# A change to a kernel

A Trainium2 kernel in raw Bass. Each change is traced through the code before it is run; then its result is given, and at the end why.

## The inputs

From the reference program:

~~~python
D_MODEL = 1024
BATCH = 1
SEQ = 1024
DEPTH = 1
DEC_BATCH = 8
DEC_SEQ = 1
PAST_LEN = 4096
PAGE_SIZE = 128
N_GROUPS = 4
W_GRP = D_MODEL // N_GROUPS
HEAD_DIM = 64
H_A = W_GRP // HEAD_DIM
H_C = W_GRP // HEAD_DIM
H_M = 4
HEAD_DIM_M = W_GRP // H_M
G_B = 4
GB_DIM = W_GRP // G_B
CHUNK = 128
QBLK = 128
C_PAIRS = ((128, 1), (512, 4), (2048, 16))
C_WIN = 2048
N_MEM = 256
N_BUCKETS = 32
MAX_DIST = 2048
CONV_W = 3
D_FF = ((8 * D_MODEL // 3 + 127) // 128) * 128
FORGET_BIAS_MEAN = 2.0
EPS = 1e-6
NEG = -1e30
PROJ_WIDTHS = (W_GRP, W_GRP, W_GRP, H_A, W_GRP, W_GRP, W_GRP, W_GRP, W_GRP, W_GRP)
D_IN = sum(PROJ_WIDTHS)
kernel_name = 'hybrid_fox_sgu_dilated_mem_decoder_step'
_drawn_inputs = setup_inputs
def setup_inputs(seed: int = 0) -> dict:
    key = jax.random.key(seed)
    ks = iter(jax.random.split(key, 40))
    def nrm(shape, scale=1.0):
        return scale * jax.random.normal(next(ks), shape, jnp.float32)
    n_pages = PAST_LEN // PAGE_SIZE
    n_used = DEC_BATCH * n_pages
    n_pool = n_used + (n_used + 3) // 4
    cw = min(C_WIN, PAST_LEN)
    page_table = jax.random.permutation(next(ks), n_pool)[:n_used].reshape(DEC_BATCH, n_pages).astype(jnp.int32)
    return {
        'x_prompt': nrm((BATCH, SEQ, D_MODEL)),
        'x_sample': nrm((DEC_BATCH, DEC_SEQ, D_MODEL)),
        'mem_prompt': nrm((BATCH, N_MEM, D_MODEL)),
        'cache_a_k': nrm((DEPTH, n_pool, PAGE_SIZE, H_A, HEAD_DIM)),
        'cache_a_v': nrm((DEPTH, n_pool, PAGE_SIZE, H_A, HEAD_DIM)),
        'cache_a_logf': jax.nn.log_sigmoid(FORGET_BIAS_MEAN + nrm((DEPTH, n_pool, PAGE_SIZE, H_A))),
        'cache_c_k': nrm((DEPTH, DEC_BATCH, cw, H_C, HEAD_DIM)),
        'cache_c_v': nrm((DEPTH, DEC_BATCH, cw, H_C, HEAD_DIM)),
        'cache_mem_k': nrm((DEPTH, DEC_BATCH, N_MEM, H_M, HEAD_DIM_M)),
        'cache_mem_v': nrm((DEPTH, DEC_BATCH, N_MEM, H_M, HEAD_DIM_M)),
        'state_ffn_conv': nrm((DEPTH, DEC_BATCH, CONV_W - 1, 2 * D_FF)),
        'page_table': page_table,
        'norm_mix': 1.0 + nrm((DEPTH, D_MODEL), 0.02),
        'w_in': nrm((DEPTH, D_MODEL, D_IN), D_MODEL ** -0.5),
        'b_forget': FORGET_BIAS_MEAN + nrm((DEPTH, H_A), 0.5),
        'qk_gain': 1.0 + nrm((DEPTH, 6, HEAD_DIM), 0.02),
        'w_spatial': nrm((DEPTH, G_B, CHUNK, CHUNK), CHUNK ** -0.5),
        'b_spatial': 1.0 + nrm((DEPTH, G_B, CHUNK), 0.1),
        'rel_bias': nrm((N_BUCKETS, H_C), 0.1),
        'norm_mem': 1.0 + nrm((DEPTH, D_MODEL), 0.02),
        'w_mem_kv': nrm((DEPTH, D_MODEL, 2 * W_GRP), D_MODEL ** -0.5),
        'norm_out': 1.0 + nrm((DEPTH, D_MODEL), 0.02),
        'w_out': nrm((DEPTH, D_MODEL, D_MODEL), D_MODEL ** -0.5),
        'norm_ffn': 1.0 + nrm((DEPTH, D_MODEL), 0.02),
        'w_up': nrm((DEPTH, D_MODEL, 2 * D_FF), D_MODEL ** -0.5),
        'conv_w': nrm((DEPTH, CONV_W, 2 * D_FF), CONV_W ** -0.5),
        'conv_b': nrm((DEPTH, 2 * D_FF), 0.02),
        'w_down': nrm((DEPTH, D_FF, D_MODEL), D_FF ** -0.5),
    }
def setup_inputs(seed=0):
    import zlib
    import numpy as np
    out = dict(_drawn_inputs(seed))
    spreads = {}
    factors = {'norm_mix': 2.825,
     'norm_mem': 2.837,
     'norm_out': 3.573,
     'norm_ffn': 2.936,
     'conv_b': 5.106}
    for name, (base, spread) in spreads.items():
        noise = np.random.default_rng([zlib.crc32(name.encode()), seed]).standard_normal(out[name].shape)
        drawn = base * np.exp(spread * noise) if base else spread * noise
        out[name] = jnp.asarray(drawn.astype(out[name].dtype))
    for name, factor in factors.items():
        out[name] = (out[name] * factor).astype(out[name].dtype)
    return out
~~~

## The kernel

This version passes the check below. Parts that the changes do not touch are left out, as marked.

~~~python
import math
import numpy as np
import concourse.bass as bass
from concourse import mybir
from concourse.alu_op_type import AluOpType as ALU
from contextlib import ExitStack
P = 128
DM, SEQ, NSAMP, NMEM = 1024, 1024, 8, 256
COLS = NSAMP + SEQ
KC = DM // P
NT = SEQ // P
WG, HD, NH = 256, 64, 4
# ... lines 13 to 15 left out
PAGES, PSZ, NPOOL = 32, 128, 320
# ... lines 17 to 21 left out
BLK = [(0, 512), (512, 260), (772, 512), (1284, 512), (1796, 512)]
ATT, DIL, MEMG = 0, 1, 2
# ... lines 24 to 72 left out
def build(nc, t):
# ... lines 74 to 78 left out
    with ctx:
# ... lines 80 to 125 left out
        NW = 12
        whi, o = at("whi", [P, NW, 512], f32r, o); wlo, o = at("wlo", [P, NW, 512], f32r, o)
        wst, o = at("wst", [P, 4, 512], f32, o)
# ... lines 129 to 147 left out
        vst, o2 = at("vst", [P, 2, NT, 2 * HD + 2], f32, o2)
# ... lines 149 to 186 left out
        XP = {0: 0, 3: 1, 4: 2, 1: 3, 5: 4, 6: 5, 2: 6, 7: 7}
# ... lines 188 to 265 left out
        def S(name):
            if name not in sems:
                sems[name] = ctx.enter_context(nc.semaphore(name))
            return sems[name]
        units = [(5, 0), (5, 1)] + [(b, tt) for b in range(5) for tt in ["S"] + list(range(NT))]
        UI = {k: i for i, k in enumerate(units)}
        NU = len(units)
        prompt_no = {}
        for k in units:
            if k[1] != "S":
                prompt_no[k] = len(prompt_no)
        bank = {k: (6 if k[1] == "S" else (prompt_no[k] + 2 * (k[0] in (2, 3, 4))) % 4) for k in units}
        WID = [w for _, w in BLK] + [512]
        NORM = {0: (0, 8, 0), 3: (0, 8, 2), 4: (256, 4, 4), 5: (0, 4, 5)}
        COPY = {1: (0, 256), 4: (0, 256), 5: (256, 256)}
        norm_units = [k for k in units if k[0] in NORM]
        NI = {k: i for i, k in enumerate(norm_units)}
# ... lines 283 to 288 stand in the diff
            return NSAMP if k[1] == "S" else P
        def xwhere(i):
            c0, w = ((516, NMEM), (0, 516), (516, 516))[i // 8]
# ... lines 292 to 298 left out
        POS = {5: 0, 0: 1, 1: 2, 2: 3, 3: 4, 4: 5}
        WAT = [WID[b] for b in (5, 0, 1, 2, 3, 4)]
        def prev_in_bank(k):
            same = [m for m in units[:UI[k]] if bank[m] == bank[k]]
# ... lines 303 to 305 left out
        def zdst(k):
# ... lines 307 to 309 left out
            return zo[:, prompt_no[k] % 4, :]
        def chunk_turns():
            turns = {u: [] for u in range(-1, NU)}
            for b in range(1, 5):
                for kc in range(KC):
                    turns[UI[(b - 1, kc if kc < 4 else 7)]].append(POS[b] * KC + kc)
            return turns
        CT = chunk_turns()
        CT_load = {u: [q + 4 for q in CT[u] if q + 4 < 6 * KC] for u in range(NU)}
        n_out = {0: 2, 1: 1, 2: 1, 3: 2, 4: 2, 5: 2}
        NKP = 48
        k_room = {u: 0.0 for u in range(NU)}
        for u_, (b_, t_) in enumerate(units):
# ... lines 323 to 325 left out
        K_AT = {u: [] for u in range(NU)}
        acc_, n_ = 0.0, 0
        for u_ in range(NU):
            acc_ += k_room[u_]
            while n_ < NKP and acc_ * NKP >= (n_ + 1) * sum(k_room.values()) * 0.999:
                K_AT[u_].append(n_)
                n_ += 1
        assert n_ == NKP
        BIAS_PART = {units[units.index((0, 5)) + 1 + q]: q for q in range(4)}
        K_ASK = {u: [n + 4 for n in K_AT.get(u - 1, ()) if n + 4 < NKP] for u in range(NU)}
        NKA = NSAMP * PAGES // 4
# ... lines 337 to 339 left out
        o_ka = t["o_ka"]; o_va = t["o_va"]; o_kc = t["o_kc"]; o_vc = t["o_vc"]; o_mk = t["o_mk"]; o_mv = t["o_mv"]
        def load_pages(sp, pool, seq, group, slot, pages=range(4), dst=ring, sem="ring_ld"):
# ... lines 342 to 354 left out
        CROWS = [128, 96, 96]
        cm = [(DIL, c, b0) for b0 in (0, 4) for c in range(3)] + [(MEMG, c, b0) for b0 in (0, 4) for c in range(2)]
        NCM = len(cm)
        def cm_load(sp, dst, i, sem, key):
            g, c, b0 = cm[i]
            if g == DIL:
                src = ck_rows(t["cache_c_" + key], c, b0)
                n = CROWS[c]
            else:
                src = t["cache_mem_" + key][0, b0:b0 + 4, c * P:(c + 1) * P].rearrange("b r h e -> r b (h e)")
                n = P
            sp.dma_start(dst[0:n], src).then_inc(sem, 16)
        HEADS = [(ATT, hh) for hh in range(NH)] + [(MEMG, 0), (MEMG, 2)] + [(DIL, hh) for hh in range(NH)]
        PAIR = [0, 0, 1, 1, 2, 3, 4, 4, 5, 5]
        PAIR_GROUP = [ATT, ATT, MEMG, MEMG, DIL, DIL]
        STEPS = len(HEADS) * NT
# ... lines 371 to 377 left out
        p_no = {x: n + 1 for n, x in enumerate(PROD)}
# ... lines 379 to 385 left out
        g_end = {d: max(n for n in range(NG) if d in GRAN[n][0]) for d in range(KC)}
        XT = [7, 6, 5, 4, 3, 2, 1, 0, "S"]
        SX = {0: 0, 2: 1, 3: 2, 1: 3}
# ... lines 389 to 395 stand in the diff
            return HEADS[H][0] != MEMG
        def prep_piece(H, s):
            if H + 1 >= len(HEADS):
# ... lines 399 to 404 left out
        def qtile(g):
            H, s = divmod(g, NT)
            return s if not two(H) else ALTERNATE_0[s] if H == 0 else ALTERNATE[s] if H + 1 < len(HEADS) else NT - 1 - s
        big_to = [0]
        for g_ in range(STEPS):
            big_to.append(big_to[-1] + (nblk(g_) > 4))
        FIRST = {"k0": 4, "k1": 5, "q1": 6, "q0": 7}
        prep_list = [(H, p) for H in range(len(HEADS)) for p in ((PREP_TWO if two(H) else PREP_MEM).values() if H else FIRST)]
        PN = {k: i + 1 for i, k in enumerate(prep_list)}
        def pbank(H, piece):
            return FIRST[piece] if H == 0 else 7 if (H, piece) == (1, "k0") else 3
        NVA = NSAMP * PAGES // 4
        NV = NVA + NCM
        def vset(k):
            if k < NVA:
                return k // 8, k % 8 == 0, k % 8 == 7
            i = k - NVA
# ... lines 422 to 428 stand in the diff
            [C0 + (k - VM) * 25 // (NV - VM) for k in range(VM, NV)]
        for k_ in range(32, NVA):
            v_step[k_] = max(v_step[k_], M0 + 6)
        V_AT = {}
        for k_, g_ in enumerate(v_step):
            V_AT.setdefault(g_, []).append(k_)
        def v_total(k):
            return 16 * (k // 4 + 1)
        def k_total(n):
            return 64 * (n // 4 + 1) if n < NKA else 64 * (NKA // 4) + 16 * ((n - NKA) // 4 + 1)
        SET_END = {}
# ... lines 440 to 449 stand in the diff
        def _(sp):
            sp.dma_start(prm_a[:, :], t["prm"][:, 0:PR["gain"][1]]).then_inc(S("prm_ld"), 16)
            def w_load(q):
                b, kc = divmod(q, KC)
                b -= 1
                src = t["w_in"][0, kc * P:(kc + 1) * P, BLK[b][0]:BLK[b][0] + WID[b]] if b >= 0 else \
# ... lines 456 to 458 left out
                sp.dma_start(wst[:, q % 4, 0:WID[b]], src).then_inc(S(f"stage_ld{q % 4}"), 16)
# ... lines 460 to 476 left out
            def outputs(k):
                b, tt = k
                n = prompt_no[k]
                z = zo[:, n % 4, :]
                r = slice(tt * P, (tt + 1) * P)
                so = S(f"zo_out{n % 4}")
                if b == 2:
                    sp.wait_ge(S("ob_ready"), tt + 1)
                    sp.dma_start(scr_b[r, :], ob[:, tt % 2, :]).then_inc(S(f"ob_out{tt % 2}"), 16)
                    return
                if b in NORM:
                    sp.wait_ge(S("zo_dve"), NI[k] + 1)
                if b in COPY:
                    sp.wait_ge(S("act_z"), UI[k] + 1)
# ... lines 491 to 496 stand in the diff
                grp, par = PAIR_GROUP[hp], hp % 2
                nk = 2 if grp == MEMG else NT
                qd, kd = (qst0, kst0) if hp == 0 else (qst[:, par], kst[:, par])
                sp.dma_start(qd[:, :, :], pair(scr_q[grp], hp % 2)).then_inc(S(f"qk_ld{par}"), 16)
                sp.dma_start(kd[:, 0:nk, :], pair((o_ka, o_kc, o_mk)[grp], hp % 2)).then_inc(S(f"qk_ld{par}"), 16)
            def toe_load(dst, row, sem):
                r = row + 3 if row else 0
                src = scr_r[r:r + 1, 0:SEQ]
                sp.dma_start(dst, bass.AP(src.tensor, src.offset, [[1, P], [1, SEQ]])).then_inc(S(sem), 16)
            def k_load(n):
                sp.wait_ge(S("k_used"), n - 3)
                if n < NKA:
                    load_pages(sp, kpool, n // 8, n % 8, n % 4)
                else:
                    cm_load(sp, ring[:, n % 4], n - NKA, S(f"ring_ld{n % 4}"), "k")
            for u, k in enumerate(units):
# ... lines 513 to 515 left out
                if k == (0, 5):
# ... lines 517 to 519 left out
                    for s4 in range(4):
                        load_pages(sp, kpool, 0, s4, s4)
                if k == (2, 2):
                    for s4 in range(4):
                        uses = [m for m in prompt_no if prompt_no[m] % 4 == s4 and m[0] in (0, 5)]
                        sp.wait_ge(S(f"zo_out{s4}"), 16 * sum(n_out[m[0]] for m in uses))
                    sp.wait_ge(S("lft_pe"), 10)
                    qk_load(0)
                if u >= 2 and units[u - 2][1] != "S" and units[u - 2][0] != 2:
                    outputs(units[u - 2])
                if u >= 4 and units[u - 4][1] != "S" and units[u - 4][0] == 2:
                    outputs(units[u - 4])
# ... lines 532 to 540 left out
                if k == (4, 1):
                    sp.wait_ge(S("w_split"), 6 * KC)
                    sp.wait_ge(S("rdram"), 32)
# ... lines 544 to 549 stand in the diff
                        for i, part in enumerate(parts):
# ... lines 551 to 576 stand in the diff
                    sp.dma_start(scr_qs[2], zs[:, BLK[4][0] + WG:BLK[4][0] + 2 * WG]).then_inc(S("qs_dram"), 16)
                    sp.dma_start(t["o_zs"], zs[:, :]).then_inc(S("out"), 16)
                if g == 4:
                    v_load(1)
# ... lines 581 to 588 left out
                if s == 0 and H in (2, 3, 4, 6):
                    sp.wait_ge(S("p_tp"), PN[{2: (1, "q0"), 3: (3, "q0"), 4: (4, "q1"), 6: (5, "q1")}[H]])
                    qk_load({2: 2, 3: 3, 4: 4, 6: 5}[H])
                if s == 3 and H in (2, 4, 5, 6):
                    sp.wait_ge(S("s_pv"), 8 * H)
                    v_load({2: 2, 4: 3, 5: 4, 6: 5}[H])
                if g == 33:
                    sp.wait_ge(S("k_used"), NKA)
                    sp.wait_ge(S("qb_ld"), 32)
                    sp.dma_start(qb[:, :, :], bass.AP(scr_qs.tensor, scr_qs[2].offset, [[0, P], [1, 8 * WG]])).then_inc(S("qb_ld"), 16)
                if g - 2 in CMK_AT and CMK_AT[g - 2] + 4 < NCM:
                    k_load(NKA + 4 + CMK_AT[g - 2])
# ... lines 601 to 612 left out
            sp.wait_ge(S("k_used"), NKA + NCM)
# ... lines 614 to 636 left out
            sp.wait_ge(S("s_pv"), STEPS)
# ... lines 638 to 680 left out
            def down_load(n):
# ... lines 682 to 685 left out
                src = dnL[fa_:fb_, :, dd[0] * P:dd[0] * P + w].rearrange("f p c -> p f c")
                dst = dnr[n % 2][:, 0:(fb_ - fa_) * w].rearrange("p (f c) -> p f c", c=w)
                sp.dma_start(dst, src).then_inc(S(f"wgt_ld{n % 2}"), 16)
# ... lines 689 to 736 left out
            def wait(self, name, c):
                if c > self.cur.get(name, 0):
                    self.cur[name] = c
                    self.eng.wait_ge(S(name), c)
        def zview(k):
            return ps[0:rows(k), bank[k], :]
        def wait_zo_free(e, k):
            n = prompt_no[k]
            if n >= 4:
# ... lines 746 to 749 left out
                if done:
                    e.wait_ge(S(f"zo_out{n % 4}"), 16 * done)
# ... lines 752 to 761 left out
        def U3(par):
            return ps[:, 3 * par:3 * par + 3, 0:CH]
# ... lines 764 to 766 left out
        def _(pe):
# ... lines 768 to 772 left out
            for c in range(3):
                n = CROWS[c]
                o_ = NR + sum(CROWS[:c])
# ... lines 776 to 806 left out
            def sgu(tt):
# ... lines 808 to 814 left out
                v = zo[:, prompt_no[k] % 4, WG:2 * WG]
# ... lines 816 to 820 left out
            def prep(H, piece):
                hp, i = PAIR[H], int(piece[1])
                src = (qst if piece[0] == "q" else kst)[:, hp % 2]
                bank_ = pbank(H, piece)
                if hp == 0:
                    src = qst0 if piece[0] == "q" else kst0
                T_.wait(f"qk_ld{hp % 2}", 32 * (hp // 2 + 1))
                if (H, piece) == (1, "k1"):
                    T_.wait("act_z", NU)
                elif H > 0:
                    T_.wait("p_lo", PN[(H, piece)] - 1)
                nb = 2 if piece == "k0" and not two(H) else 4
                for j in range(nb):
                    m = pe.transpose(ps[:, bank_, j * P:(j + 1) * P], src[:, 4 * i + j, :], ident)
# ... lines 835 to 838 left out
            def qk(g):
                H, s = divmod(g, NT)
                W = P * nblk(g)
# ... lines 842 to 848 stand in the diff
                if s == 1 and two(H):
                    T_.wait("p_lo", PN[(H, "q0")])
                if s == 4 and not two(H):
                    T_.wait("p_lo", PN[(H, "q1")])
                if s == 0:
                    T_.wait("p_lo", PN[(H, "q1" if two(H) else "q0")])
                    if HEADS[H][0] == ATT:
                        T_.wait(f"c_ld{H % 2}", 16 * (H // 2 + 1))
                        T_.wait("q_ones", 1 if H == 0 else 3)
                    else:
                        T_.wait("q_ones", H % 2 + 4)
                slot_free(g)
                if g in (48, 60):
                    T_.wait("gmax", 3 if g == 48 else 4)
                if g == 58:
                    T_.wait("mx", 4)
                p, bank_ = H % 2, 2 * (g % 2)
                if two(H):
                    q0 = qtile(g) * P
                    for c in range(0, W, 512):
                        w = min(512, W - c)
                        out = ps[:, bank_ + c // 512, 0:w]
                        pe.matmul(out, qhl[:, p, q0:q0 + P], khh[:, p, c:c + w], start=True, stop=False)
                        i = pe.matmul(out, q1c[0:HD + 2, p, q0:q0 + P], klc[:, p, c:c + w], start=False, stop=True)
                else:
                    q_ = qhl if s < 4 else q1c
                    for a in range(2):
                        q0, c = a * 512 + (s % 4) * P, a * NMEM
                        out = ps[:, bank_, c:c + NMEM]
                        pe.matmul(out, q_[:, p, q0:q0 + P], khh[:, p, c:c + NMEM], start=True, stop=False)
                        i = pe.matmul(out, q_[0:HD + 2, p, q0:q0 + P], klc[:, p, c:c + NMEM], start=False, stop=True)
                i.then_inc(S("s_qk"), 1)
            CUT_KC = 5
            for u, k in enumerate(units):
                b, tt = k
                pk = prev_in_bank(k)
                if k == units[NU - 1]:
# ... lines 886 to 898 left out
                for kc in range(KC):
                    if tt == "S" or (b == 5 and tt == 0):
                        pe.wait_ge(S("w_split"), POS[b] * KC + kc + 1)
                    if b == 0:
# ... lines 903 to 909 stand in the diff
                    pe.matmul(out, lh, whi[:, sl, 0:w], start=(kc == 0), stop=False)
                    pe.matmul(out, lh, wlo[:, sl, 0:w], start=False, stop=False)
                    i = pe.matmul(out, ll, whi[:, sl, 0:w], start=False, stop=(kc == KC - 1))
                    if tt == NT - 1 or (b == 5 and tt == 1):
                        i.then_inc(S("w_used"), 1)
                    elif kc == KC - 1:
# ... lines 916 to 921 stand in the diff
                if k == (5, 0):
                    stats(0)
                if k == (0, "S"):
# ... lines 925 to 955 left out
                        i = pe.transpose(ps[:, 5, (j - 4) * P:(j - 3) * P], lg[:, g % 2, j * P:(j + 1) * P], ident)
                    i.then_inc(S("s_tpb"), 1)
            def pv_(g):
                H, s = divmod(g, NT)
                hp, nb = PAIR[H], nblk(g)
                T_.wait(f"v_ld{hp % 2}", 16 * (hp // 2 + 1))
                T_.wait("dve_set", 7)
                T_.wait("s_eva", g + 1)
                T_.wait("s_evb", big_to[g + 1])
                T_.wait("s_o", g)
                for j in range(nb):
                    if two(H):
                        i = pe.matmul(ps[:, 6, 0:HD + 1], pts[:, g % 2, j, :], vst[:, hp % 2, j, VCOL[H % 2]],
                                      start=(j == 0), stop=(j == nb - 1))
                    else:
                        a, m = divmod(j, 2)
                        i = pe.matmul(ps[:, 6, a * (HD + 1):(a + 1) * (HD + 1)], pts[:, g % 2, j, :], vst[:, hp % 2, m, VCOL[a]],
                                      start=(m == 0), stop=(m == 1))
                i.then_inc(S("s_pv"), 1)
            def v_sum(k):
                n, first, final = vset(k)
                T_.wait("dve_set", 7)
# ... lines 978 to 981 left out
                for q in range(4):
                    if k < NVA:
                        e_, v = sA[:, k // 8, 4 * (k % 8) + q, :], vring[:, k % 4, q, :]
                    else:
                        grp, c, b0 = cm[k - NVA]
                        nk = CROWS[c] if grp == DIL else P
                        e_, v = (sC if grp == DIL else sM)[0:nk, c, b0 + q, :], vring[0:nk, k % 4, q, :]
                    m = pe.matmul(ps[32 * q:32 * q + NH, 7, 0:WG], e_, v, start=first, stop=final)
                m.then_inc(S("v_used"), 1)
            def turn(x):
                tt = XT[x]
                T_.wait("o_scaled", x + 1)
                if x < 2:
                    T_.wait("s_nm", STEPS - 1 + x)
                if x == 2:
                    T_.wait("den_cp", 1)
                    T_.wait("s_o", STEPS)
                if x == 4:
                    T_.wait("s_eva", STEPS)
# ... lines 1001 to 1003 left out
                for j in range(KC):
                    src = oS[:, j // 2, (j % 2) * P:(j % 2 + 1) * P] if tt == "S" else oN[:, tt, j * P:(j + 1) * P]
                    m = pe.transpose(OBANK(x, r)[:, j // 4, j % 4, :], src, ident[0:r, 0:r])
                m.then_inc(S("ot_pe"), 1)
            for g in range(STEPS + 3):
                if 0 <= g - 2 < STEPS:
                    tp(g - 2)
                H, s = divmod(g, NT)
# ... lines 1012 to 1018 stand in the diff
                mine = V_AT.get(g, ())
                late = [k for k in mine if any(vset(n)[1] for n in mine if n <= k)]
# ... lines 1021 to 1023 left out
                if g == STEPS - 6:
# ... lines 1025 to 1031 left out
                if 0 <= g - 3 < STEPS:
# ... lines 1033 to 1035 left out
                if g in TURN_MAX:
                    i = TURN_MAX[g]
                    grp, a, b, bank_, c0 = GMAX[i]
                    T_.wait("pm", i + 1)
                    T_.wait("s_nm", g)
                    pe.transpose(ps[0:b - a, bank_, c0:c0 + P], small[:, grp, a:b], ident).then_inc(S("mx_pe"), 1)
                if g in SEND_MAX:
                    i = SEND_MAX[g]
                    grp, a, b, bank_, c0 = GMAX[i]
# ... lines 1045 to 1048 left out
                if STEPS - 1 <= g < STEPS + 1:
                    turn(g - STEPS + 1)
            def product(par, lhs_hi, lhs_lo, rhs_hi, rhs_lo, nk, before=None):
                for n in range(nk):
# ... lines 1053 to 1056 left out
                    for ch in range(3):
                        out = ps[:, 3 * par + ch, 0:CH]
# ... lines 1059 to 1061 left out
                        i = pe.matmul(out, lhs_lo(kc), rhs_hi(kc)[:, cs], start=False, stop=(n == nk - 1))
# ... lines 1063 to 1073 left out
            pe.wait_ge(S("s_exp"), STEPS)
# ... lines 1075 to 1172 left out
            for n, (dd, fa_, fb_) in enumerate(GRAN):
# ... lines 1174 to 1191 left out
        def _(act):
            def split_hi(q):
                w = WAT[q // KC]
# ... lines 1195 to 1201 stand in the diff
                if i >= 2 * KC:
                    act.wait_ge(S("w_used"), kc + 1)
                act.activation(hhi[:, kc, c], xslot(i), ACT.Copy, scale=gain[:, g, kc:kc + 1]).then_inc(S("x_hi"), 1)
# ... lines 1205 to 1228 left out
            act.wait_ge(S("dve_set"), 1)
            act.wait_ge(S("const_ld"), 96)
            def second_half():
                for i in range(2 * KC, 3 * KC):
                    x_hi(i)
                    x_square(i)
                    if i in (19, 20):
                        act.wait_ge(S("lft_pe"), 4 * (i - 18))
                        act.activation(lft[:, i - 19].rearrange("p h c -> p (h c)"), ps[:, 4 + i - 19, :], ACT.Copy)\
                            .then_inc(S("lft_cp"), 1)
                act.wait_ge(S("lsuf"), 1)
            def bias_copies():
                act.wait_ge(S("rdram"), 32)
                for i in range(2):
                    act.wait_ge(S("lft_pe"), 8 + i + 1)
                    for b4 in range(4):
                        v = ps[:, 4 + i, :].rearrange("p (h b g q) -> p b q g h", h=NH, b=4, q=4)[:, b4]
                        m = act.activation(bias_k[:, :, 8 * (4 * i + b4):8 * (4 * i + b4) + 8, :], v, ACT.Copy)
# ... lines 1247 to 1252 left out
            def evict(u, k):
# ... lines 1254 to 1262 left out
                act.wait_ge(S("z_done"), u + 1)
# ... lines 1264 to 1269 left out
                if b in COPY:
# ... lines 1271 to 1273 left out
                    m = act.activation(dst[:, c0:c0 + w], z[:, c0:c0 + w], ACT.Copy, scale=rx)
                if b == 2:
                    m = act.activation(dst[:, 0:512], z[:, :], ACT.Gelu_apprx_tanh, scale=rx)
                if b in NORM:
# ... lines 1278 to 1280 left out
                    if u == NU - 1:
                        act.activation(dst[:, c0:c0 + nh * HD], z[:, c0:c0 + nh * HD], ACT.Copy, scale=rx)
# ... lines 1283 to 1296 left out
                if k == (2, 4):
                    act.wait_ge(S("csum_pe"), 2)
                    act.activation(crow[:, 0, :], ps[0:32, 7, 64:64 + P], ACT.Copy).then_inc(S("crow"), 1)
                    act.activation(crow[:, 2, :], ones[0:32, :], ACT.Copy, scale=0.0).then_inc(S("crow"), 1)
# ... lines 1301 to 1305 left out
            def first_hi(piece):
                T_.wait("p_tp", PN[(0, piece)])
# ... lines 1308 to 1316 left out
            def tail_copy(i, piece):
                T_.wait("p_lo", PN[(0, piece)])
                act.activation(cut_tails[:, i, :], ps[0:HD, FIRST[piece], FREE - 512:512], ACT.Copy).then_inc(S("tail_cp"), 1)
            def tail_hi():
                T_.wait("tail_cp", 2)
                act.activation(khh[HD:P, 0, FREE:SEQ], cut_tails[:, 0, :], ACT.Copy)
                act.activation(khh[0:HD, 0, FREE:SEQ], cut_tails[:, 0, :], ACT.Copy)
                act.activation(qhl[0:HD, 0, FREE:SEQ], cut_tails[:, 1, :], ACT.Copy, scale=gcol(0, 0))
                act.activation(q1c[0:HD, 0, FREE:SEQ], cut_tails[:, 1, :], ACT.Copy, scale=gcol(0, 0)).then_inc(S("tail_hi"), 1)
            def hi(H, piece):
                T_.wait("p_tp", PN[(H, piece)])
                i, p = int(piece[1]), H % 2
                if not two(H):
                    for a in range(2):
                        r0 = a * HD
                        if piece[0] == "q":
                            m = act.activation((q1c if i else qhl)[0:HD, p, a * 512:(a + 1) * 512], ps[r0:r0 + HD, 3, 0:512], ACT.Copy,
                                               scale=gcol(H, r0))
                        else:
                            c, z = slice(a * NMEM, (a + 1) * NMEM), ps[r0:r0 + HD, 3, 0:NMEM]
                            act.activation(khh[HD:P, p, c], z, ACT.Copy)
                            m = act.activation(khh[0:HD, p, c], z, ACT.Copy)
                    m.then_inc(S("p_hi"), 1)
                    return
                c, r0 = slice(i * 512, i * 512 + 512), p * HD
                if piece[0] == "q":
                    z = ps[r0:r0 + HD, pbank(H, piece), 0:512]
                    act.activation(qhl[0:HD, p, c], z, ACT.Copy, scale=gcol(H, r0))
                    m = act.activation(q1c[0:HD, p, c], z, ACT.Copy, scale=gcol(H, r0))
                else:
                    z = ps[r0:r0 + HD, pbank(H, piece), 0:512]
                    act.activation(khh[HD:P, p, c], z, ACT.Copy)
                    m = act.activation(khh[0:HD, p, c], z, ACT.Copy)
                m.then_inc(S("p_hi"), 1)
            def ex(g):
                W = P * nblk(g)
                T_.wait("s_nm", g + 1)
                if not two(g // NT):
                    T_.wait("s_tpa", g - 1)
                if two(g // NT):
                    m = act.activation(lg[:, g % 2, 0:W], lg[:, g % 2, 0:W], ACT.Exp, scale=-1.0, bias=nm[:, g % 2, 0:1])
                else:
                    for a in range(2):
                        c = slice(a * NMEM, (a + 1) * NMEM)
                        m = act.activation(lg[:, g % 2, c], SBANK(g % 2)[:, c], ACT.Exp, bias=nm[:, g % 2, 1 + a:2 + a])
                m.then_inc(S("s_exp"), 1)
            def eva(g):
# ... lines 1364 to 1366 left out
                act.activation(pts[:, g % 2, 0:nb, :].rearrange("p b c -> p (b c)"), ps[:, 4, 0:nb * P],
                               ACT.Copy).then_inc(S("s_eva"), 1)
            def set_copy(n, k):
                T_.wait("v_used", k + 1)
                for s4 in range(4):
                    T_.wait(f"zo_out{s4}", 16 * sum(n_out[m[0]] for m in prompt_no if prompt_no[m] % 4 == s4 and m[0] != 2))
                act.activation(mkd[:, n, :], ps[:, 7, 0:WG], ACT.Copy).then_inc(S("acc_cp"), 1)
# ... lines 1374 to 1391 left out
            def w_out_hi(d):
# ... lines 1393 to 1395 left out
                act.activation(woh(d), wost(d)[:, :, :], ACT.Copy).then_inc(S("wo_hi"), 1)
            def turn_hi(x):
                r = NSAMP if XT[x] == "S" else P
                act.wait_ge(S("ot_pe"), x + 1)
                act.activation(ocols(hhi, x), OBANK(x, r), ACT.Copy).then_inc(S("o_hi"), 1)
            for piece in FIRST:
                first_hi(piece)
            tail_copy(0, "k1")
# ... lines 1404 to 1413 stand in the diff
                if 0 <= g - 2 < STEPS:
# ... lines 1415 to 1435 stand in the diff
                if g == 50:
                    samp_exp_cm(1, sC)
                    samp_exp_new()
                if g == 61:
                    samp_exp_cm(2, sM)
                if 36 <= g < 52:
                    T_.wait("ob_ld", 16)
                    T_.wait("dve_set", 7)
# ... lines 1444 to 1449 left out
            act.wait_ge(S("s_pv"), STEPS)
# ... lines 1451 to 1470 left out
            def scale_x2(d):
# ... lines 1472 to 1474 left out
                src = x2[:, XP[kc], :]
                act.activation(hgl[:, 0:COLS] if d == KC - 1 else src, src, ACT.Copy, scale=gain[:, 3, kc:kc + 1])\
                    .then_inc(S("hg"), 1)
            def x_high(dst, src):
                act.activation(dst, src, ACT.Copy).then_inc(S("mv_hi"), 1)
            def w_high(p, a, b):
                act.activation(uph[p % 2][:, a:b, :], upr[p % 2][:, a:b, :], ACT.Copy).then_inc(S("st_hi"), 1)
# ... lines 1482 to 1579 left out
            def down_hi(n):
# ... lines 1581 to 1583 left out
                act.activation(dnh[n % 2][:, 0:w], dnr[n % 2][:, 0:w], ACT.Copy).then_inc(S("st_hi"), 1)
# ... lines 1585 to 1626 left out
        def _(dve):
# ... lines 1628 to 1632 left out
            dve.memset(ssx[:, :], 1.0).then_inc(S("dve_set"), 1)
            dve.memset(fa[:, :], 0.0).then_inc(S("dve_set"), 1)
            dve.memset(epsc[:, :], EPS).then_inc(S("dve_set"), 1)
            dve.memset(lmask[:, :], 1.0).then_inc(S("dve_set"), 1)
            dve.wait_ge(S("dve_set"), 4)
            dve.memset(lmask[:, ::PAGES], 0.0).then_inc(S("dve_set"), 1)
# ... lines 1639 to 1656 left out
                    dve.tensor_copy(ssx[:, 11:14], ps[:, 7, 300:303])
                dve.tensor_copy(ssx[:, a:b], ps[:, 7, 288 + a:288 + b]).then_inc(S("st_cp"), 1)
            dve.wait_ge(S("prm_ld"), 16)
# ... lines 1660 to 1666 stand in the diff
                c, w, kc, g = xwhere(i)
                dve.scalar_tensor_tensor(out=hlo[:, kc, c], in0=xslot(i), scalar=gain[:, g, kc:kc + 1],
                                         in1=hhi[:, kc, c].bitcast(f32), op0=ALU.mult, op1=ALU.subtract)\
# ... lines 1670 to 1679 left out
            def second_half():
# ... lines 1681 to 1684 left out
                dve.wait_ge(S("dve_set"), 5)
# ... lines 1686 to 1708 left out
            def reduce_sq(k):
                c0, nh, g0 = NORM[k[0]]
                r, i = rows(k), NI[k]
                dve.wait_ge(S("act_z"), UI[k] + 1)
                if i >= 2:
                    dve.wait_ge(S("rs_norm"), i - 1)
                dve.tensor_reduce(out=ssn[0:r, i % 2, 0:nh], in_=sq[0:r, i % 2, 0:nh * HD].rearrange("p (h e) -> p h e", e=HD),
                                  axis=AX.X, op=ALU.add).then_inc(S("ss_dve"), 1)
            def finish_norm(k):
# ... lines 1718 to 1728 left out
                if k == units[NU - 1]:
# ... lines 1730 to 1745 left out
            def forget(k):
                r = rows(k)
                dve.wait_ge(S("act_z"), UI[k] + 1)
                if k[1] == "S":
                    out = fa[0:r, 32:36]
                    dve.wait_ge(S("dve_set"), 2)
# ... lines 1752 to 1793 left out
            def column_max(i):
                grp, a, b, bank_, c0 = GMAX[i]
# ... lines 1796 to 1798 left out
            def max_copy(i):
                grp, a, b, bank_, c0 = GMAX[i]
                T_.wait("mx_pe", 2 * i + 2)
                dve.tensor_copy(small[:, grp, 64 + a:64 + b], ps[:, bank_, c0 + P:c0 + P + b - a]).then_inc(S("gmax"), 1)
# ... lines 1803 to 1892 left out
            def lo(H, piece):
                T_.wait("p_hi", PN[(H, piece)])
                i, p = int(piece[1]), H % 2
                if not two(H):
# ... lines 1897 to 1906 left out
                    m.then_inc(S("p_lo"), 1)
# ... lines 1908 to 1916 left out
                m.then_inc(S("p_lo"), 1)
            def first_lo(piece):
                T_.wait("p_hi", PN[(0, piece)])
# ... lines 1920 to 1926 left out
                m.then_inc(S("p_lo"), 1)
            def tail_lo():
                T_.wait("tail_hi", 1)
                dve.tensor_tensor(klc[0:HD, 0, FREE:SEQ], cut_tails[:, 0, :], khh[0:HD, 0, FREE:SEQ].bitcast(f32), ALU.subtract)
                dve.scalar_tensor_tensor(out=qhl[HD:P, 0, FREE:SEQ], in0=cut_tails[:, 1, :], scalar=gcol(0, 0),
                                         in1=qhl[0:HD, 0, FREE:SEQ].bitcast(f32), op0=ALU.mult, op1=ALU.subtract)\
                    .then_inc(S("tail_lo"), 1)
            def score(g):
                H, s = divmod(g, NT)
                grp, hh = HEADS[H]
                W = P * nblk(g)
                T_.wait("s_qk", g + 1)
                if two(H):
                    if grp == ATT:
                        T_.wait("toeA_ld", 16)
                        bias_ = toeA[:, 0:W][:, ::-1]
                    else:
                        T_.wait(f"toeC_ld{hh % 2}", 16 * (hh // 2 + 1))
                        bias_ = toeC[:, hh % 2, 0:W][:, ::-1]
                    if g >= 2:
                        T_.wait("s_tpa", g - 1)
                        T_.wait("s_tpb", big_to[g - 1])
                    dve.tensor_tensor_reduce(out=lg[:, g % 2, 0:W], in0=SBANK(g % 2)[:, 0:W], in1=bias_, scale=-1.0,
                                             scalar=3.0e38, op0=ALU.add, op1=ALU.min, accum_out=nm[:, g % 2, 0:1])\
                        .then_inc(S("s_nm"), 1)
                else:
                    T_.wait("s_exp", g - 1)
                    dve.tensor_reduce(out=nm[:, g % 2, 1:3], in_=SBANK(g % 2)[:, 0:W].rearrange("p (a c) -> p a c", a=2), axis=AX.X,
                                      op=ALU.max, negate=True).then_inc(S("s_nm"), 1)
# ... lines 1956 to 1962 left out
            def out(g):
                grp, hh = HEADS[g // NT]
# ... lines 1965 to 1980 left out
            def cm_mul(i):
                grp, c, b0 = cm[i]
                nk = CROWS[c] if grp == DIL else P
                kv = ring[0:nk, i % 4]
                T_.wait("qb_ld", 32 if grp == DIL else 48)
                T_.wait(f"ring_ld{i % 4}", k_total(NKA + i))
                dve.tensor_tensor(kv, kv, (qdil if grp == DIL else qb)[0:nk, b0:b0 + 4, :], ALU.mult).then_inc(S("dve_chain"), 1)
                chain[0] += 1
                multiplied[NKA + i] = chain[0]
            def cm_sum(i):
                grp, c, b0 = cm[i]
                nk = CROWS[c] if grp == DIL else P
                kv = ring[0:nk, i % 4]
                T_.wait("dve_chain", multiplied[NKA + i])
                dst = (sC if grp == DIL else sM)[0:nk, c, b0:b0 + 4, :]
                dve.tensor_reduce(out=dst, in_=kv.rearrange("p b (h e) -> p (b h) e", e=HD), axis=AX.X, op=ALU.add)\
                    .then_inc(S("k_used"), 1)
            def dil_bias():
                T_.wait("k_used", NKA + 6)
                for c in range(3):
                    nk = CROWS[c]
                    m = dve.tensor_tensor(sC[0:nk, c], sC[0:nk, c], bsamp[0:nk, c:c + 1, :].broadcast_to([nk, 8, NH]),
# ... lines 2003 to 2058 left out
            reduce_sq(units[NU - 2])
            new_key(0)
            first_lo("k0")
            finish_norm(units[NU - 3])
            first_lo("k1")
            first_lo("q1")
            finish_norm(units[NU - 2])
            first_lo("q0")
            dve.wait_ge(S("ob_out0"), 64)
# ... lines 2068 to 2076 stand in the diff
            for g in range(STEPS + 3):
# ... lines 2078 to 2093 stand in the diff
                if g in K_STEP:
                    n = K_STEP[g]
                    T_.wait(f"ring_ld{n % 4}", k_total(n))
                    k_mul(n)
                if g - 1 in K_STEP:
                    n = K_STEP[g - 1]
                    T_.wait("dve_chain", multiplied[n])
                    k_sum(n)
                if g >= 3:
                    out(g - 3)
                if g in TURN_MAX:
# ... lines 2105 to 2111 stand in the diff
                    maxima(0, 4, 8)
                if g == 35:
                    subtract_a(1)
# ... lines 2115 to 2123 left out
                if g == 56:
                    T_.wait("k_used", NKA + NCM)
# ... lines 2126 to 2143 left out
                if g == STEPS - 3:
# ... lines 2145 to 2150 left out
                if g == STEPS - 2:
                    for x in range(2):
                        scale_last(x)
                if STEPS < g:
                    turn_lo(g - STEPS - 1)
            for x in range(2, 5):
                scale_last(x)
            dve.wait_ge(S("s_nm"), STEPS)
            dve.wait_ge(S("s_pv"), STEPS)
# ... lines 2160 to 2178 left out
            def add_x(d):
# ... lines 2180 to 2185 left out
                if d < 2:
                    for ch, cs in enumerate(OPART):
# ... lines 2188 to 2204 left out
            def x_low(dst, src, hi_):
                lows[0] += 1
                dve.wait_ge(S("mv_hi"), lows[0])
                dve.tensor_tensor(dst, src, hi_.bitcast(f32), ALU.subtract).then_inc(S("mv_lo"), 1)
# ... lines 2209 to 2415 left out
        def _(pool):
            pool.memset(nhalf[:, :], -0.5).then_inc(S("pool_chain"), 1)
            chain = [1]
            def inverse_rms(out, src, width, done, value):
                r = src.shape[0]
                n = src.shape[1]
                pool.tensor_scalar(out, src, 1.0 / width, EPS, ALU.mult, ALU.add).then_inc(S("pool_chain"), 1)
# ... lines 2423 to 2447 left out
            def v_load(k):
                if k >= 4:
                    pool.wait_ge(S("v_used"), k - 3)
                if k < NVA:
                    pool.indirect_dma_start(out=vring[:, k % 4].rearrange("p r c -> p (r c)"), out_offset=None, in_=vrows,
                                            in_offset=bass.IndirectOffsetOnAxis(ap=gtab[:, 0, k:k + 1], axis=0))\
                        .then_inc(S(f"vr_ld{k % 4}"), 16)
                else:
                    cm_load(pool, vring[:, k % 4], k - NVA, S(f"vr_ld{k % 4}"), "v")
            for u, k in enumerate(units):
# ... lines 2458 to 2465 left out
                if k == units[NU - 2]:
                    pool.wait_ge(S("rs_norm"), len(norm_units) - 2)
                    pool.wait_ge(S("z_done"), NU - 1)
                    pool.memset(q1c[HD:HD + 2, 0, 0:FREE].bitcast(f32), 1.0).then_inc(S("q_ones"), 1)
                    pool.wait_ge(S("q_ones"), 1)
                if k == units[NU - 1]:
                    pool.wait_ge(S("rs_norm"), len(norm_units) - 1)
                    pool.wait_ge(S("z_done"), NU)
# ... lines 2474 to 2487 left out
            for k in range(4, NV):
# ... lines 2489 to 2494 left out
                if k in (26, 33):
                    par = int(k == 33)
                    pool.wait_ge(S("s_qk"), 8 * (3 + par))
                    pool.memset(klc[HD:HD + 2, par, :].bitcast(f32), 0.0).then_inc(S("q_ones"), 1)
# ... lines 2499 to 2580 left out
~~~

## The check

Each version is built for the chip and then run in the instruction-level simulator with its race detector on. The run must end, and the outputs must be finite and agree with the reference within bounds. A version can fail by a data race, a semaphore race, a deadlock, NaN or inf, wrong values, a read of memory that it has not written, or a refusal by the build. The simulator fills memory that was never written with NaN and refuses most reads of bytes that still belong to an earlier tile.

## Change 1, to the kernel above

~~~diff
--- before.py
+++ after.py
@@ -283,6 +283,8 @@
         dve_units = [k for k in units if k[0] in NORM or k[0] == 1]
         DI = {k: i for i, k in enumerate(dve_units)}
         first_kg = UI[(1, 0)]
+        def wslot(q):
+            return (q + 8) % NW
         def xi(k):
             return 9 + k[1] if k[0] == 5 else (0 if k[1] == "S" else 1 + k[1])
         def rows(k):
@@ -389,7 +391,7 @@
         qdil = oN[:, :, WG:2 * WG]
         OCOL = {ATT: 0, DIL: WG, MEMG: 3 * WG}
         ALTERNATE = [7, 0, 6, 1, 5, 2, 4, 3]
-        ALTERNATE_0 = [6, 0, 7, 1, 5, 2, 4, 3]
+        ALTERNATE_0 = [6, 0, 5, 1, 7, 2, 4, 3]
         PREP_TWO = {0: "k0", 2: "k1", 4: "q1", 6: "q0"}
         PREP_MEM = {0: "k0", 3: "q0", 6: "q1"}
         def two(H):
@@ -422,7 +424,7 @@
             ends = (3, 6, 8, 10)
             n = next(x for x in range(4) if i < ends[x])
             return 8 + n, i in (0, 3, 6, 8), i + 1 == ends[n]
-        V0 = 6
+        V0 = 8
         VA, VM = 4 * NT - V0, 40
         M0, C0 = 4 * NT, 6 * NT
         v_step = [V0 + k for k in range(VA)] + [M0 + (k - VA) * 16 // (VM - VA) for k in range(VA, VM)] + \
@@ -440,10 +442,10 @@
         for k_ in range(NV):
             if vset(k_)[2]:
                 SET_END[v_step[k_]] = SET_END.get(v_step[k_], []) + [(vset(k_)[0], k_)]
-        K_STEP = {1 + 2 * i: NKP + i for i in range(NKA - NKP)}
+        K_STEP = {g_: NKP + i for i, g_ in enumerate(sorted([16] + list(range(3, 32, 2))))}
         GMAX = [(0, 0, 16, 7, 256), (0, 16, 32, 1, 0), (1, 0, 32, 1, 0), (2, 0, 32, 1, 0)]
-        TURN_MAX = {3: 0, 33: 1, 46: 2, 57: 3}
-        SEND_MAX = {4: 0, 34: 1, 47: 2, 59: 3}
+        TURN_MAX = {5: 0, 33: 1, 46: 2, 57: 3}
+        SEND_MAX = {6: 0, 34: 1, 47: 2, 59: 3}
         CMK_AT = {33 + 2 * i + (2 if i >= 6 else 0): i for i in range(NCM)}
         block = ctx.enter_context(nc.Block())
         @block.sync
@@ -491,6 +493,12 @@
                 dst = {0: (scr_q[0], o_ka), 1: (o_va,), 3: (scr_q[1], o_kc), 4: (o_vc, scr_q[2]), 5: (o_mk, o_mv)}[b]
                 for i, d in enumerate(dst):
                     sp.dma_start(d[r, :], z[:, i * WG:(i + 1) * WG]).then_inc(so, 16)
+            def v_load(hp):
+                grp, par = PAIR_GROUP[hp], hp % 2
+                nk = 2 if grp == MEMG else NT
+                c = (hp % 2) * P
+                src = (o_va, o_vc, o_mv)[grp][:, c:c + 2 * HD].rearrange("(t p) e -> p t e", p=P)
+                sp.dma_start(vst[:, par, 0:nk, 1:1 + 2 * HD], src).then_inc(S(f"v_ld{par}"), 16)
             def pair(x, hp):
                 return x[:, hp * P:(hp + 1) * P].rearrange("(t p) c -> p t c", p=P)
             def qk_load(hp):
@@ -544,6 +552,12 @@
                     toe_load(toeA[:, :], 0, "toeA_ld")
                 if k in ((4, 6), (4, 7)):
                     k_load(NKP + k[1] - 6)
+                if k == (4, 3):
+                    sp.wait_ge(S("w_used"), 5 * KC)
+                    for s4 in range(4):
+                        uses = [m for m in prompt_no if prompt_no[m] % 4 == s4 and m[0] in (0, 1, 5)]
+                        sp.wait_ge(S(f"zo_out{s4}"), 16 * sum(n_out[m[0]] for m in uses))
+                    v_load(0)
                 if k == (3, 0):
                     sp.wait_ge(S("crow"), 3)
                     for half, parts in ((0, (0, 1)), (1, (2, 2))):
@@ -551,26 +565,20 @@
                             sp.dma_start(scr_c[4 * half:4 * half + 4, i].rearrange("h (t p) -> h t p", p=P), crow[:, part, :].bitcast(f32))\
                                 .then_inc(S("crow_dram"), 16)
                     sp.dma_start(t["o_lf"], lf[:, :]).then_inc(S("out"), 16)
-            def v_load(hp):
-                grp, par = PAIR_GROUP[hp], hp % 2
-                nk = 2 if grp == MEMG else NT
-                c = (hp % 2) * P
-                src = (o_va, o_vc, o_mv)[grp][:, c:c + 2 * HD].rearrange("(t p) e -> p t e", p=P)
-                sp.dma_start(vst[:, par, 0:nk, 1:1 + 2 * HD], src).then_inc(S(f"v_ld{par}"), 16)
             def c_rows(H):
                 sp.dma_start(klc[HD:HD + 2, H % 2, :].bitcast(f32), scr_c[H]).then_inc(S(f"c_ld{H % 2}"), 16)
             sp.wait_ge(S("z_done"), NU)
-            v_load(0)
             k_load(NKP + 2)
             c_rows(1)
             qk_load(1)
             outputs(units[NU - 2])
             k_load(NKP + 3)
-            outputs(units[NU - 1])
             for g in range(STEPS):
                 H, s = divmod(g, NT)
                 if g - 2 in K_STEP:
                     k_load(K_STEP[g - 2] + 4)
+                if g == 6:
+                    outputs(units[NU - 1])
                 if g == 10:
                     sp.wait_ge(S("zs_norm"), 3)
                     sp.dma_start(scr_qs[1], zs[:, BLK[3][0]:BLK[3][0] + WG]).then_inc(S("qs_dram"), 16)
@@ -842,7 +850,7 @@
                 if g < 2:
                     T_.wait("act_z", UI[units[NU - 3 + g]] + 1)
                     T_.wait("dve_z", DI[units[NU - 3 + g]] + 1)
-                if g == 2:
+                if g == 4:
                     T_.wait("tail_lo", 1)
                     T_.wait("c_tail", 16)
                     T_.wait("q_ones", 2)
@@ -903,7 +911,7 @@
                         pe.wait_ge(S("x_split"), KC + kc + 1 if tt in ("S", 0, 1, 2) else 2 * KC + kc + 1)
                     if b == 5:
                         pe.wait_ge(S("x_split"), kc + 1)
-                    sl = (POS[b] * KC + kc) % NW
+                    sl = wslot(POS[b] * KC + kc)
                     w = WID[b]
                     lh, ll = hhi[:, kc, c0:c0 + P], hlo[:, kc, c0:c0 + P]
                     out = ps[:, bank[k], 0:w]
@@ -916,6 +924,7 @@
                         i.then_inc(S("z_done"), 1)
                     if k == units[NU - 1] and kc == CUT_KC:
                         qk(0)
+                        qk(1)
                 if tt == NT - 1 or (b == 5 and tt == 1):
                     pe.wait_ge(S("w_used"), (POS[b] + 1) * KC)
                     pe.sem_inc(S("z_done"), 1)
@@ -1012,7 +1021,7 @@
                 piece = prep_piece(H, s)
                 if piece and g not in (0, 2):
                     prep(H + 1, piece)
-                if 0 < g < STEPS:
+                if 1 < g < STEPS:
                     qk(g)
                 if g in (0, 2):
                     prep(1, piece)
@@ -1195,7 +1204,7 @@
                 act.wait_ge(S(f"stage_ld{q % 4}"), 16 * (q // 4 + 1))
                 if q >= NW:
                     act.wait_ge(S("w_used"), q - NW + 1)
-                act.activation(whi[:, q % NW, 0:w], wst[:, q % 4, 0:w], ACT.Copy).then_inc(S("w_hi"), 1)
+                act.activation(whi[:, wslot(q), 0:w], wst[:, q % 4, 0:w], ACT.Copy).then_inc(S("w_hi"), 1)
             def x_hi(i):
                 act.wait_ge(xsem(i), xtotal(i))
                 c, w, kc, g = xwhere(i)
@@ -1404,10 +1413,9 @@
             tail_copy(1, "q1")
             act.activation(fb[:, 0:1], fb[:, 0:1], ACT.Exp)
             ex(0)
-            act.wait_ge(S("z_done"), NU)
+            ex(1)
+            evict(NU - 1, units[NU - 1])
             act.dma_start(klc[HD:HD + 2, 0, FREE:SEQ].bitcast(f32), scr_c[0][:, FREE:SEQ]).then_inc(S("c_tail"), 16)
-            tail_hi()
-            evict(NU - 1, units[NU - 1])
             for g in range(STEPS + 4):
                 for n, k in SET_END.get(g - 1, ()):
                     set_copy(n, k)
@@ -1415,21 +1423,24 @@
                     eva(g - 2)
                 H, s = divmod(g, NT)
                 piece = prep_piece(H, s)
-                if piece and g:
+                if piece and g > 2:
                     hi(H + 1, piece)
+                if g == 3:
+                    hi(1, "k1")
                 if g >= STEPS - 4:
                     T_.wait("s_o", g - 3)
                     o_square(1, qtile(g - 4))
-                if 0 < g < STEPS:
+                if 1 < g < STEPS:
                     ex(g)
-                if g == 1:
+                if g == 2:
+                    tail_hi()
                     hi(1, "k0")
                 if g == 73:
                     T_.wait("s_nm", 9 * NT)
                     w_out_hi(0)
                 if STEPS <= g < STEPS + 2:
                     turn_hi(g - STEPS)
-                if g == 5:
+                if g == 7:
                     samp_exp(0)
                 if g == 36:
                     samp_exp(1)
@@ -1660,7 +1671,7 @@
             def split_lo(q):
                 dve.wait_ge(S("w_hi"), q + 1)
                 w = WAT[q // KC]
-                dve.tensor_tensor(wlo[:, q % NW, 0:w], wst[:, q % 4, 0:w], whi[:, q % NW, 0:w].bitcast(f32),
+                dve.tensor_tensor(wlo[:, wslot(q), 0:w], wst[:, q % 4, 0:w], whi[:, wslot(q), 0:w].bitcast(f32),
                                   ALU.subtract).then_inc(S("w_split"), 1)
             def x_lo(i):
                 dve.wait_ge(S("x_hi"), i + 1)
@@ -2068,9 +2079,9 @@
             dve.wait_ge(S("ob_out1"), 64)
             dve.wait_ge(S("crow_dram"), 64)
             score(0)
+            score(1)
             forget_bias(0)
-            tail_lo()
-            reduce_sq(units[NU - 1])
+            dve.wait_ge(S("z_done"), NU)
             dve.memset(vst.rearrange("p a t e -> p (a t) e")[:, :, 0:2 * HD + 2:2 * HD + 1], 1.0).then_inc(S("dve_set"), 1)
             dve.memset(sso[:, :], 1.0)
             dve.memset(sC[:, :, :, :], NEG)
@@ -2078,16 +2089,18 @@
                 H, s = divmod(g, NT)
                 if 0 <= g - 2 < STEPS:
                     evb(g - 2)
-                if 0 < g < STEPS:
+                if 1 < g < STEPS:
                     score(g)
                 piece = prep_piece(*divmod(g - 1, NT)) if g > 1 else None
                 if g == 2:
+                    tail_lo()
                     lo(1, "k0")
-                    dve.wait_ge(S("p_lo"), PN[(1, "k0")])
+                if g == 4:
+                    reduce_sq(units[NU - 1])
                     dve.memset(ps[:, 7, 0:WG], 0.0).then_inc(S("dve_set"), 1)
                     dve.wait_ge(S("dve_set"), 7)
                     maxima(0, 0, 4)
-                if g == 4:
+                if g == 6:
                     finish_norm(units[NU - 1])
                 if piece:
                     lo((g - 1) // NT + 1, piece)
@@ -2105,7 +2118,7 @@
                     column_max(TURN_MAX[g])
                 if g in SEND_MAX:
                     max_copy(SEND_MAX[g])
-                if g == 4:
+                if g == 6:
                     subtract_a(0)
                 if g == 32:
                     forget_bias(1)
~~~

### Trace

1. The diff, hunk by hunk.
 - `wslot(q) = (q+8)%NW` is new and names the slots of `whi`/`wlo`.
 - `ALTERNATE_0` puts tile 7 at step 4 and tile 5 at step 2.
 - `V0` goes from 6 to 8.
 - `K_STEP` becomes odd steps 3..31 plus 16. `TURN_MAX`/`SEND_MAX` entry 0 moves to 5/6.
 - `v_load` moves up, and `v_load(0)` is issued at unit (4,3) after `w_used` and `zo_out` waits.
 - `outputs(units[NU-1])` moves to g=6.
 - PE: the tail waits move to qk(4); qk(1) runs inside the last unit.
 - ACT: ex(1) and the last evict move early; `tail_hi` and hi(1,"k0") go to g=2, hi(1,"k1") to g=3.
 - DVE: score(1) is early and a `z_done` wait is added; `tail_lo` is at g=2; `reduce_sq`, the bank 7 memset and `maxima(0,0,4)` are at g=4; `finish_norm` and `subtract_a(0)` are at g=6.

2. Weight slots. Do writers and readers agree? `split_hi`, `split_lo` and the matmul loop all use `wslot`. The reuse distance is still 12, so `w_used >= q-NW+1` still guards the slot. Chunks 40..47 take (48..55)%12 = 0..7, and 36..39 took 8..11. `w_used >= 40` therefore frees slots 8..11 only. Which bytes `vst` overlays is on left-out lines, so that overlap cannot be settled here.

3. Early `v_load(0)`: is `o_va` landed? The waits sum `n_out` over b in (0,1,5) per `zo_out` slot. Outputs of b=3 increment the same semaphores, but `wait_zo_free` is the guard meant to make a slot's next eviction wait for its earlier outputs. SP has issued (3,7)'s needs by (4,3), so `w_used` 40 can arrive. The memset's columns 0 and 129 are disjoint from the DMA's 1..128.

4. qk(1) in the last unit. It is tile 0, W=128, bank 2 only. Prompt 41 of (4,7) sits in bank (41+2)%4=3, and (4,6) sat in bank 2. The waits name `units[NU-2]` = (4,6) for g=1, so bank 2 is free. It needs p_lo 4 from `first_lo("q0")`, ahead of score(0) on DVE. Where PE calls prep for q0 is left out.

5. Tail. Tiles 6, 0, 5, 1 precede tile 7, so the first full-width step is g=4, where the tail waits now stand. ACT g=2 runs ex(2) and `tail_hi`; DVE g=2 runs score(2) and `tail_lo`. Neither needs qk(4). `q_ones` 2 comes from Pool lines partly left out.

6. `K_STEP` has 15 odd steps plus 16, making 16 = 64-48 entries. Step 3 multiplies 48 and step 4 sums it; SP's k_load(52) at g=5 waits `k_used` 49, which that sum gives. Steps 15, 16, 17 give 54, 55, 56, each in its own ring slot. The last is 63 at 31, summed at 32, ahead of the wait at SP g=33.

7. Removed `dve.wait_ge(S("p_lo"), PN[(1, "k0")])` before the bank 7 memset: can the memset overtake lo(1,"k0")'s read? At g=4 PE runs prep(1,"q1") first, which waits p_lo for (1,"k1"), and then qk(4). score(4) waits `s_qk` 5 and precedes the memset, so the read has completed. Step 6's neighbours do not disturb this.

8. Who waits for the moved memset? Count `dve_set`: `ssx` 1, `fa` 2, `epsc` 3, `lmask` 4, the `lmask` stride 5, the `vst` ones 6, and `memset(ps[:, 7, 0:WG])` 7. The line after it, `dve.wait_ge(S("dve_set"), 7)`, agrees. Printed users of value 7 are `v_sum` (first at g=8), ACT from g=36, and `pv_`: `T_.wait("dve_set", 7)`.

9. When does `pv_` run? The PE loop to `STEPS + 3` has `if 0 <= g - 3 < STEPS:` in the place of the value product, and DVE has `if g >= 3: out(g - 3)`. So pv_(0) belongs to g=3 on PE, after qk(3) and before anything of g=4. Its other waits (`s_eva` 1, `big_to[1]`, `s_o` 0, `v_ld0` 16) can be met.

10. Run the two queues.
 - PE g=2: tp(0), qk(2), prep(1,"k1"). PE g=3: tp(1), qk(3), then pv_(0) waits for `dve_set` 7.
 - DVE g=2: evb(0), score(2), tail_lo, lo(1,"k0"); nothing raises `dve_set` any more. It stands at 6.
 - DVE g=3: score(3), lo(1,"k1"), k_mul(48), out(0). out(0) takes the product of step 0 from bank 6, which pv_(0) must write and signal through `s_pv`.
 - DVE g=4: evb(2) needs tp(2) (tile 5 has 6 blocks), and score(4) needs `s_qk` 5. Only after these come `reduce_sq` and the memset giving 7.

11. Can the memset be reached some other way? tp(2) and qk(4) are PE work of g=4, behind pv_(0) in the same stream. `s_qk` stops at 4, as qk(0)..qk(3) give 4. Even leaving out(0) aside, score(4) cannot pass, so `dve_set` stays 6 and pv_(0) never starts. Each engine has its own program counter and they meet only through semaphores, as the Trainium skill states in its architecture overview, so a wait at the head of PE's stream holds everything behind it.

12. Did the earlier order close this? The memset stood at DVE g=2 after score(2), which needs only qk(2), ahead of pv_(0). The `vst` memset alone gives 6, so no other printed increment replaces it. ACT and Pool increment other names in the printed code.

13. Weighing. The cycle pv_(0) → `dve_set` 7 → score(4) → qk(4) → pv_(0) holds on every schedule, since both streams are in order. The left-out lines around the pv_ call are the only soft spot, and DVE's out(g-3) supports the placing at g=3. The `vst` overlap remains unproven and would matter less. The forecast is that the run stops early in the attention loop, with PE waiting on `dve_set` and DVE on PE.

Verdict before the run: it deadlocks (chance of passing: 6 in 100).

### Result

The version deadlocked.

~~~text
DeadlockException: Deadlock detected!
simulate(): machine quiescent with 8 timeline(s) still parked — deadlock:
  Core 0: PE waits for DVE, DVE waits for PE.
  Core 0: PE is stuck at I-4970 (EventSemaphore, just before kernel.py:977): dve_set (Sem199) is 6 and must be >= 7. DVE I-17169 (Memset, kernel.py:2100) would add 1, but comes 8 instructions after I-17158, where DVE is stuck.
  Core 0: DVE is stuck at I-17158 (Reciprocal, kernel.py:1980): s_pv (Sem150) is 0 and must be >= 1. PE I-4977 (Matmult, kernel.py:977) would add 1, but comes 7 instructions after I-4970, where PE is stuck; 79 more instructions would add to it.
  Core 0: PL is stuck at I-19642 (EventSemaphore, just before kernel.py:2435): ss_dve (Sem227) is 28 and must be >= 29. DVE I-17168 (TensorReduce, kernel.py:1726) would add 1, but comes 7 instructions after I-17158, where DVE is stuck.
  Core 0: SP is stuck at I-2246 (TensorLoad, kernel.py:345): k_used (Sem131) is 48 and must be >= 49. DVE I-17176 (TensorReduce, kernel.py:1718) would add 1, but comes 12 instructions after I-17158, where DVE is stuck; 25 more instructions would add to it.
  Core 0: ACT is stuck at I-14922 (EventSemaphore, just before kernel.py:1376): s_tpa (Sem195) is 2 and must be >= 3. PE I-4983 (Matmult, kernel.py:959) would add 1, but comes 12 instructions after I-4970, where PE is stuck; 77 more instructions would add to it.
~~~

## Trying a fix

Steps 8 to 10 found this cycle: PE holds at `dve_set` 6 of 7 and DVE at `s_pv` 0 of 1. `pv_` reads the `vst` ones, increment 6, and never bank 7, increment 7. It has to wait for 6; `v_sum` keeps 7.

~~~diff
--- before.py
+++ after.py
@@ -969,5 +969,5 @@
                 hp, nb = PAIR[H], nblk(g)
                 T_.wait(f"v_ld{hp % 2}", 16 * (hp // 2 + 1))
-                T_.wait("dve_set", 7)
+                T_.wait("dve_set", 6)
                 T_.wait("s_eva", g + 1)
                 T_.wait("s_evb", big_to[g + 1])
~~~

`dve_set` already stands at 6, so `pv_(0)` can run, out(0) gets its product and qk(4) follows. The uncounted increment 7 comes after score(4), hence after the wait in `pv_(0)`, so no semaphore race is expected. Two risks remain: `q_ones` 2 likely precedes Pool's wait on `ss_dve` 29, but rests on left-out lines, and the early `v_load(0)` may meet bytes still in use. Both seem less likely than a pass. Chance of passing: 80 in 100.

The patched version passed the check.

The run confirms that `pv_` needs only six increments of `dve_set`, and that the doubts about `q_ones`, which rested on left-out lines, and about the early `v_load(0)` showed no fault in the simulator; the patched version was not run on a chip. The patch cures the fault and adds no order. It gives up nothing of the change: the bank 7 memset stays at g=4, with `v_sum` still waiting for it.

## Why change 1 failed

The deciding rule comes from the code: a wait must not need an increment that stands, in another engine's stream, behind that engine's wait for something the waiter does only after its own wait. In the original kernel the wait on 7 was stricter than `pv_` needed, but safe, because the memset came at g=2, ahead of out(0). A chip would hang too: the Trainium skill's architecture overview has engines run independent streams joined only by semaphores.

The trace in hindsight. Steps 8 to 10 decided it. Step 9 inferred the place of the `pv_` call, which stands on left-out lines; the message confirms it.

Step 12, "score(2), which needs only qk(2)", is incomplete as a list of waits: the code of score(2) also names `toeA_ld` 16, `s_tpa` 1 and `s_tpb` at `big_to[1]`. Its conclusion stands, because score(0) has already waited for `toeA_ld` 16 and PE runs tp(0) before qk(2). It also leaves out lo(1, "k0") and the wait on `p_lo` that stood before the memset; neither needs pv_(0). Step 13's cycle through "score(4) → qk(4)" is a real dependency but not where DVE stopped; it stopped in out(0), as step 10 held.

Steps 2, 3 and 5 rested partly on left-out lines. The patched version keeps the early `v_load(0)` and passed the simulator, so the doubt about the `vst` overlap showed no fault there; no run tested that hunk alone.

To carry over. When an increment of a counted semaphore moves later in one engine's stream, check every wait for that count in other engines, and whether the engine that increments now waits first for work that one of those waiters does only after its own wait.
